# A change to a kernel

A Trainium2 kernel in raw Bass. Each change is traced through the code before it is run; then its result is given, and at the end why.

## The inputs

From the reference program:

~~~python
D_MODEL = 1024
BATCH = 1
SEQ = 512
DEPTH = 2
CHUNK = 64
N_MIXERS = 4
GROUP_W = D_MODEL // N_MIXERS
RET_HEADS = 4
RET_DIM = GROUP_W // RET_HEADS
SWA_Q_HEADS = 4
SWA_KV_HEADS = 2
SWA_DIM = GROUP_W // SWA_Q_HEADS
SWA_WINDOW = 128
SWA_PREV_CHUNKS = SWA_WINDOW // CHUNK - 1
MLA_HEADS = 4
MLA_NOPE = GROUP_W // MLA_HEADS
MLA_ROPE = MLA_NOPE // 2
MLA_V = GROUP_W // MLA_HEADS
MLA_Q_RANK = 3 * GROUP_W // 4
MLA_KV_RANK = GROUP_W // 2
QBLOCK = 128
S5_GROUP_CH = 16
S5_GROUPS = GROUP_W // S5_GROUP_CH
S5_STATE = 64
XA_HEADS = 4
XA_DIM = D_MODEL // XA_HEADS
MEM_TOKENS = 256
PEER_HEADS = 8
PEER_NKEYS = 128
PEER_EXPERTS = PEER_NKEYS * PEER_NKEYS
PEER_TOPK = 16
PEER_HALF = 128
PEER_BLOCK = 128
ROPE_THETA = 10000.0
EPS = 1e-6
NEG = -1e30
RET_COLS = 4 * RET_HEADS * RET_DIM
SWA_COLS = SWA_Q_HEADS * SWA_DIM + 2 * SWA_KV_HEADS * SWA_DIM
MLA_COLS = MLA_Q_RANK + MLA_KV_RANK + MLA_ROPE
S5_COLS = GROUP_W
N_IN = RET_COLS + SWA_COLS + MLA_COLS + S5_COLS
~~~

The reference program's inputs, by name, type and shape:

~~~text
x: float32 [1, 512, 1024]
mem: float32 [1, 256, 1024]
positions: int32 [1, 512]
g_mix: float32 [2, 1024]
w_in: float32 [2, 1024, 2144]
swa_sinks: float32 [2, 4]
swa_gq: float32 [2, 64]
swa_gk: float32 [2, 64]
mla_g_cq: float32 [2, 192]
mla_g_ckv: float32 [2, 128]
mla_w_uq: float32 [2, 192, 384]
mla_w_ukv: float32 [2, 128, 512]
mla_gq: float32 [2, 96]
mla_gk: float32 [2, 96]
s5_a_re: float32 [2, 16, 64]
s5_a_im: float32 [2, 16, 64]
s5_log_dt: float32 [2, 16]
s5_b_re: float32 [2, 16, 64, 16]
s5_b_im: float32 [2, 16, 64, 16]
s5_c_re: float32 [2, 16, 16, 64]
s5_c_im: float32 [2, 16, 16, 64]
s5_d: float32 [2, 256]
s5_w_glu: float32 [2, 256, 512]
g_out: float32 [2, 1024]
w_out: float32 [2, 1024, 1024]
g_xa: float32 [2, 1024]
g_mem: float32 [2, 1024]
xa_wq: float32 [2, 1024, 1024]
xa_wk: float32 [2, 1024, 1024]
xa_wv: float32 [2, 1024, 1024]
xa_wo: float32 [2, 1024, 1024]
xa_gq: float32 [2, 256]
xa_gk: float32 [2, 256]
g_ffn: float32 [2, 1024]
peer_wq: float32 [2, 1024, 2048]
peer_keys: float32 [2, 8, 2, 128, 128]
peer_u: float32 [2, 16384, 1024]
peer_v: float32 [2, 16384, 1024]
~~~

## The kernel

This version passes the check below. Parts that the changes do not touch are left out, as marked.

~~~python
import math
import numpy as np
import concourse.bass as bass
from concourse import mybir
from contextlib import ExitStack
F32 = mybir.dt.float32
I32 = mybir.dt.int32
U32 = mybir.dt.uint32
F32R = mybir.dt.float32r
ALU = mybir.AluOpType
ACT = mybir.ActivationFunctionType
AX = mybir.AxisListType
P = 128
DM = 1024
SEQ = 512
DEPTH = 2
CHUNK = 64
GW = 256
KT = DM // P
TT = SEQ // P
HD = 64
NH = 4
MEM = 256
MT = MEM // P
Q_RANK, KV_RANK, ROPE = 192, 128, 32
MD = HD + ROPE
XD = 256
PH, TOPK, NKEY = 8, 16, 128
EPS = 1e-6
# ... lines 30 to 39 left out
    def one(self):
        self.n += 1
        return 1
def bcast(ap, axis, n):
    v = ap.unsqueeze(axis)
    shape = list(v.shape)
    shape[axis] = n
    return v.to_broadcast(shape)
# ... lines 48 to 51 left out
    def at(self, name):
        v = self.i[name][bass.ds(self.layer, 1)]
        axes = " ".join("abcde"[:len(v.shape) - 1])
        rest = axes[2:]
        return v.rearrange(f"o {axes} -> (o a) {rest}") if rest else v.rearrange("o a -> (o a)")
# ... lines 57 to 83 left out
def rotate(e, done, tl, o1, o2, x1, x2, c, s, t1, t2):
# ... lines 85 to 87 left out
    e.tensor_tensor(o1, t1, t2, ALU.subtract).then_inc(done, tl.one())
    e.wait_ge(done, tl.n)
    e.tensor_tensor(t1, x1, s, ALU.mult).then_inc(done, tl.one())
    e.tensor_tensor(t2, x2, c, ALU.mult).then_inc(done, tl.one())
    e.wait_ge(done, tl.n)
# ... lines 93 to 114 stand in the diff
def transpose_job(e, dst, srcs, ident, pe_jobs):
    for k, s in enumerate(srcs):
        m = e.transpose(dst[0:s.shape[1], k * P:(k + 1) * P], s, ident)
    m.then_inc(pe_jobs, 1)
def matmul_job(e, dst, pairs, pe_jobs):
    for k, (lhsT, rhs) in enumerate(pairs):
        m = e.matmul(dst, lhsT, rhs, start=(k == 0), stop=(k == len(pairs) - 1))
    m.then_inc(pe_jobs, 1)
def high_part(e, n, k, dst, pe_jobs, highs):
    e.wait_ge(pe_jobs, n + 1)
    e.activation(dst, k.bank[n % 8][:, :].rearrange("p (k t) -> p k t", k=4), ACT.Copy).then_inc(highs, 1)
def low_part(e, n, k, high, dst, highs, count, freed):
    e.wait_ge(highs, count)
    e.tensor_tensor(dst, k.bank[n % 8][:, :].rearrange("p (k t) -> p k t", k=4), high.bitcast(F32), ALU.subtract).then_inc(freed, 1)
def quarter(a, t, half):
    return a[:, half * 4:half * 4 + 4, t * P:(t + 1) * P]
class Stream:
    RAW, SPLIT = 4, 4
    def __init__(self, k, name, ctx, sems, blocks):
        self.k, self.blocks = k, blocks
        self.raw = k.sb(name + "_raw", [P, self.RAW, 512], ctx=ctx)
        self.high = k.sb(name + "_high", [P, self.SPLIT, 512], F32R, ctx=ctx)
        self.low = k.sb(name + "_low", [P, self.SPLIT, 512], F32R, ctx=ctx)
        self.rounded, self.split, self.used = sems[0:3]
        self.loaded = sems[3:3 + self.RAW]
    def load(self, e):
        for i in range(KT * len(self.blocks)):
            rows, col, width, _, _ = self.blocks[i // KT]
# ... lines 143 to 151 stand in the diff
                _, _, _, first, jobs = self.blocks[old // KT]
                e.wait_ge(pe_jobs, first + jobs)
            elif old >= 0:
                e.wait_ge(self.used, old // KT * (KT - 1) + old % KT + 1)
            e.activation(self.high[:, i % self.SPLIT, 0:width], self.raw[:, i % self.RAW, 0:width], ACT.Copy).then_inc(self.rounded, 1)
    def low_block(self, e, b):
        width = self.blocks[b][2]
        for i in range(KT * b, KT * (b + 1)):
            e.wait_ge(self.rounded, i + 1)
            e.tensor_tensor(self.low[:, i % self.SPLIT, 0:width], self.raw[:, i % self.RAW, 0:width],
                            self.high[:, i % self.SPLIT, 0:width].bitcast(F32), ALU.subtract).then_inc(self.split, 1)
    def multiply(self, e, b, high, low, columns, owners, freed, pe_jobs):
        _, _, width, first, jobs = self.blocks[b]
        for j in range(jobs):
            bank_free(e, first + j, owners, freed)
        for q in range(KT):
            i = KT * b + q
            e.wait_ge(self.split, i + 1)
            for j in range(jobs):
                some = slice(j * P, (j + 1) * P)
                dst = self.k.bank[(first + j) % 8]
                for m, (ours, theirs) in enumerate(((self.high, high), (self.low, high), (self.high, low))):
                    w, a = ours[:, i % self.SPLIT, :], theirs[:, q, :]
                    if columns:
                        mm = e.matmul(dst[:, 0:a.shape[1]], w[:, some], a, start=(q == 0 and m == 0), stop=(q == KT - 1 and m == 2))
                    else:
                        mm = e.matmul(dst[:, 0:width], a[:, some], w[:, 0:width], start=(q == 0 and m == 0), stop=(q == KT - 1 and m == 2))
                if q == KT - 1:
                    mm.then_inc(pe_jobs, 1)
            if q < KT - 1:
                mm.then_inc(self.used, 1)
class Unit:
    def __init__(self, scores, nk, scale, mask, sink, values, width, out):
        self.scores, self.nk, self.scale, self.mask, self.sink = scores, nk, scale, mask, sink
        self.values, self.width, self.out = values, width, out
RING = 3
def attend_owners(units):
    owners = []
# ... lines 190 to 199 left out
def attend_tensor(e, k, units, base, owners, freed, pe_jobs, p_ring, pt_ring, p_ready):
    for s in range(len(units) + 2):
# ... lines 202 to 211 left out
        if s >= 2:
            u, n = units[s - 2], base + attend_job(units, s, 2)
            bank_free(e, n, owners, freed)
            turned = base + attend_job(units, s - 1, 1)
# ... lines 216 to 218 left out
def attend_vector(e, k, units, base, owners, done, tl, pe_jobs, vector_freed, s_ring, m, negm, sums, rsum, esink,
                  s_ready, p_ready, sink_ready):
    for s in range(len(units) + 2):
        if s < len(units):
# ... lines 223 to 227 left out
            src, dst = k.bank[n % 8][:, 0:w], s_ring[:, s % RING, 0:w]
# ... lines 229 to 252 left out
def attend_scalar(e, k, units, base, pe_jobs, scalar_freed, s_ring, p_ring, pt_ring, negm, sums, esink,
                  s_ready, p_ready, sink_ready):
    for s in range(len(units) + 1):
        if s < len(units):
# ... lines 257 to 263 left out
            e.activation(p_ring[:, s % RING, 0:w], s_ring[:, s % RING, 0:w], ACT.Exp, bias=negm[:, s:s + 1],
                         accum_out=sums[:, s:s + 1]).then_inc(p_ready, 1)
        if s >= 1:
# ... lines 267 to 271 left out
            e.activation(pt_ring[:, (s - 1) % RING, 0:w], k.bank[n % 8][:, 0:w], ACT.Copy).then_inc(scalar_freed, 1)
def projection(k, z, uT, s5):
    nc, i = k.nc, k.i
    squares_ready, to_root, rooted, rows_ready, pe_jobs, vector_freed, scalar_freed, g_loaded, \
        par_loaded, vec, dt_ready, exp_ready, adt_ready, angle_ready, sine_ready, unit_ready, pool, highs = k.sems[:18]
    owners = ["V"] * 8 + ["A"] * 18
    freed = {"V": vector_freed, "A": scalar_freed}
    blocks = Z_BLOCKS + [(Z_TOK, GW)]
    with ExitStack() as c:
        g = k.sb("g_mix", [P, DM], ctx=c)
        xn = k.sb("xn", [P, TT, DM], ctx=c)
        hh, hl = (k.sb(n, [P, KT, SEQ], F32R, ctx=c) for n in ("m_hh", "m_hl"))
        ss, ms, rs = (k.sb(n, [P, 8], ctx=c) for n in ("ss", "ms", "rs"))
        w_in = k.at("w_in").rearrange("(k p) n -> p k n", p=P)
        stream = Stream(k, "m_w", c, k.sems[18:25], [(w_in, col, n, 8 + 4 * b, 4 if b < 4 else 2) for b, (col, n) in enumerate(blocks)])
# ... lines 287 to 290 left out
        q1, q2 = (k.sb(n, [P, 8, SEQ // 2], ctx=c) for n in ("s5_q1", "s5_q2"))
        with nc.Block() as block:
            @block.sync
            def _(e):
                for name, dst in (("s5_are", are), ("s5_aim", aim), ("s5_ldt", dt)):
                    e.dma_start(dst[:, :], k.at(name)).then_inc(par_loaded, 16)
# ... lines 297 to 299 left out
            def _(e):
                e.wait_ge(par_loaded, 48)
                e.activation(dt[:, :], dt[:, :], ACT.Exp).then_inc(dt_ready, 1)
                e.wait_ge(adt_ready, 1)
                e.activation(s5.mag[:, :], adt[:, :], ACT.Exp).then_inc(exp_ready, 1)
                e.wait_ge(angle_ready, 1)
                e.activation(s5.sn[:, :], red[:, :], ACT.Sin).then_inc(sine_ready, 1)
# ... lines 307 to 316 stand in the diff
                    for t in range(TT if b < 4 else 2):
                        n = 8 + 4 * b + t
                        e.wait_ge(pe_jobs, n + 1)
                        dst = z[:, t, col:col + width] if b < 4 else uT[:, t, :]
                        e.activation(dst, k.bank[n % 8][:, 0:dst.shape[1]], ACT.Copy).then_inc(scalar_freed, 1)
            @block.vector
            def _(e):
# ... lines 324 to 331 left out
                e.sem_inc(angle_ready)
# ... lines 333 to 337 left out
                e.reciprocal(den[:, :], den[:, :]).then_inc(done, tl.one())
# ... lines 339 to 355 left out
                e.tensor_tensor(t1[:, :], t1[:, :], t2[:, :], ALU.subtract).then_inc(done, tl.one())
# ... lines 357 to 366 left out
            def _(e):
                tl = Tally()
                E = s5.E
# ... lines 370 to 377 left out
                while n < SEQ:
                    pr, pi = (bcast(pw[:, at + x, :], 2, n) for x in range(2))
                    a, b = q1[:, :, 0:n], q2[:, :, 0:n]
                    er, ei = E[:, 0, :, 0:n], E[:, 1, :, 0:n]
                    for dst, u, v, op in ((0, pr, pi, ALU.subtract), (1, pi, pr, ALU.add)):
                        e.tensor_tensor(a, er, u, ALU.mult).then_inc(pool, tl.one())
                        e.tensor_tensor(b, ei, v, ALU.mult).then_inc(pool, tl.one())
                        e.wait_ge(pool, tl.n)
                        e.tensor_tensor(E[:, dst, :, n:2 * n], a, b, op).then_inc(pool, tl.one())
                        e.wait_ge(pool, tl.n)
                    if 2 * n < SEQ:
# ... lines 389 to 394 left out
                        e.tensor_tensor(pw[:, nxt, :], a, b, ALU.subtract).then_inc(pool, tl.one())
# ... lines 396 to 403 left out
            def _(e):
                for n in range(8):
                    t, half = n // 2, n % 2
                    e.wait_ge(rows_ready, t + 1)
                    transpose_job(e, k.bank[n], [xn[:, t, (half * 4 + q) * P:(half * 4 + q + 1) * P] for q in range(4)],
                                  k.ident[:, :], pe_jobs)
                e.wait_ge(vector_freed, 8)
                for b in range(len(blocks)):
                    stream.multiply(e, b, hh, hl, b == 4, owners, freed, pe_jobs)
        k.section_ends()
# ... lines 414 to 420 stand in the diff
        cz = k.sb("s5_cz", [P, 2, 8, P], ctx=c)
# ... lines 422 to 428 stand in the diff
        with nc.Block() as block:
            @block.sync
            def _(e):
                e.dma_start(b[:, :, :, :], k.at("s5_b")).then_inc(b_loaded, 16)
# ... lines 433 to 436 left out
            def _(e):
                def input_of(j):
                    if j >= 3:
                        e.wait_ge(bu_read, j - 2)
                    for part in range(2):
                        e.matmul(k.bank[2 * (j % 3) + part][:, :], b[:, part, j, :], uT[:, j // 4, :],
                                 start=True, stop=True).then_inc(pe_jobs, 1)
                e.wait_ge(b_loaded, 16)
                input_of(0)
                input_of(1)
                e.wait_ge(c_ready, 1)
# ... lines 448 to 454 stand in the diff
                    m.then_inc(y_done, 1)
                e.wait_ge(gelu_ready, 2)
                e.wait_ge(o_loaded, 32)
                e.wait_ge(bu_read, 8)
                for t in range(TT):
# ... lines 460 to 486 stand in the diff
                    e.scalar_tensor_tensor(out=a1[:, :] if q else a2[:, :], in0=uT[:, q, :], scalar=d[:, q:q + 1],
                                           in1=k.bank[6 + q][:, :], op0=ALU.mult, op1=ALU.add).then_inc(d_ready, 1)
                for t in range(TT):
                    e.wait_ge(sig_ready, t + 1)
                    e.tensor_tensor(y[:, t, 3, :], k.bank[t][:, 0:GW], sig[:, t, :], ALU.mult).then_inc(done, tl.one())
            @block.gpsimd
            def _(e):
                tl = Tally()
                e.wait_ge(c_loaded, 16)
                zr, zi = bcast(s5.zr[:, :], 2, P), bcast(s5.zi[:, :], 2, P)
                cr, ci = cc[:, 0, :, :], cc[:, 1, :, :]
                e.tensor_tensor(q1[:, :, :], cr, zr, ALU.mult).then_inc(pool, tl.one())
                e.tensor_tensor(q2[:, :, :], ci, zi, ALU.mult).then_inc(pool, tl.one())
                e.wait_ge(pool, tl.n)
                e.tensor_tensor(cz[:, 0, :, :], q1[:, :, :], q2[:, :, :], ALU.subtract).then_inc(pool, tl.one())
                e.wait_ge(pool, tl.n)
# ... lines 503 to 532 stand in the diff
                for t in range(TT):
                    e.wait_ge(pe_jobs, 16 + t + 1)
                    e.activation(sig[:, t, :], k.bank[t][:, GW:2 * GW], ACT.Sigmoid).then_inc(sig_ready, 1)
        k.section_ends()
def retention(k, z, y):
    nc = k.nc
    m_loaded, pe_jobs, vec, rows_ready, vector_freed, scalar_freed, silu_ready, to_root, rooted = k.sems[:9]
    owners = ["A"] * 8 + ["V"] * 16 + ["A"] * 4
    freed = {"V": vector_freed, "A": scalar_freed}
    widths = [SEQ - P * j for j in range(TT)]
    starts = [sum(widths[:j]) for j in range(TT)]
    with ExitStack() as c:
# ... lines 545 to 551 left out
        mu, var, rs = (k.sb(n, [P, TT * NH], ctx=c) for n in ("r_mu", "r_var", "r_rs"))
        with nc.Block() as block:
# ... lines 554 to 557 left out
            def _(e):
# ... lines 559 to 566 left out
                e.sem_inc(rows_ready)
                e.wait_ge(m_loaded, 16)
                for n in range(8, 24):
                    h, j = (n - 8) // TT, (n - 8) % TT
                    e.wait_ge(pe_jobs, n + 1)
                    e.tensor_tensor(sm[:, h, starts[j]:starts[j] + widths[j]], k.bank[n % 8][:, 0:widths[j]],
                                    mask[:, h, 0:widths[j]], ALU.mult).then_inc(vector_freed, 1)
                e.wait_ge(scalar_freed, 12)
                e.tensor_reduce(mu[:, :], o[:, :, :], AX.X, ALU.add).then_inc(done, tl.one())
# ... lines 576 to 578 left out
                e.tensor_tensor(cen[:, :, :], o[:, :, :], bcast(mu[:, :], 2, HD), ALU.subtract).then_inc(done, tl.one())
# ... lines 580 to 582 left out
                e.tensor_reduce(var[:, :], sq[:, :, :], AX.X, ALU.add).then_inc(done, tl.one())
# ... lines 584 to 628 left out
def window_and_latent(k, z, y):
# ... lines 630 to 632 left out
    owners = ["V"] * 3 + ["A"] * 8 + ["A"] * 14
    freed = {"V": vector_freed, "A": scalar_freed}
    NW = 6
    with ExitStack() as c:
        def sb(name, shape, dt=F32):
            return k.sb("a_" + name, shape, dt, ctx=c)
        gw, gq, gk = sb("gw", [P, NW * HD]), sb("gq", [P, MD]), sb("gk", [P, MD])
# ... lines 640 to 650 left out
        st = sb("st", [P, 24])
# ... lines 652 to 675 left out
        owners = owners + attend_owners(units)
        with nc.Block() as block:
# ... lines 678 to 784 left out
            def _(e):
# ... lines 786 to 801 left out
                for n in range(17, 25):
                    e.wait_ge(pe_jobs, n + 1)
                    e.activation(mT[:, n - 17, :], k.bank[n % 8][0:MD, :], ACT.Copy).then_inc(scalar_freed, 1)
# ... lines 805 to 807 left out
            def _(e):
# ... lines 809 to 812 left out
                e.wait_ge(vector_freed, 3)
# ... lines 814 to 828 left out
                for n in range(17, 25):
                    bank_free(e, n, owners, freed)
                    h = n - 17
                    src = mq if h < NH else kf
# ... lines 833 to 836 left out
def mix_out(k, y):
    nc = k.nc
    g_loaded, squares_ready, to_root, rooted, rows_ready, pe_jobs, vector_freed, vec, highs = k.sems[:9]
    owners = ["V"] * 16
    freed = {"V": vector_freed}
    G = TT * 4
    with ExitStack() as c:
        g = k.sb("o_g", [P, DM], ctx=c)
        junk = k.sb("o_junk", [P, GW], ctx=c)
        hh, hl = (k.sb(n, [P, KT, SEQ], F32R, ctx=c) for n in ("o_hh", "o_hl"))
        yn = k.sb("o_yn", [P, G, GW], ctx=c)
        ss, ms, rs = (k.sb(n, [P, G], ctx=c) for n in ("o_ss", "o_ms", "o_rs"))
        w_out = k.at("w_out").rearrange("(k p) n -> p k n", p=P)
        stream = Stream(k, "o_w", c, k.sems[9:16], [(w_out, b * 512, 512, 8 + 4 * b, 4) for b in range(2)])
        yv = y[:, :, :, :].rearrange("p t m d -> p (t m) d")
        with nc.Block() as block:
            @block.sync
            def _(e):
                e.dma_start(g[:, :], k.at("g_out")).then_inc(g_loaded, 16)
# ... lines 856 to 871 stand in the diff
                    stream.low_block(e, b)
# ... lines 873 to 888 stand in the diff
                    b, t = (n - 8) // TT, (n - 8) % TT
                    e.wait_ge(pe_jobs, n + 1)
                    xs = k.x_sb[:, t, b * 512:(b + 1) * 512]
                    e.tensor_tensor(xs, xs, k.bank[n % 8][:, :], ALU.add).then_inc(vector_freed, 1)
            @block.tensor
            def _(e):
                for n in range(8):
                    t, half = n // 2, n % 2
                    e.wait_ge(rows_ready, 4 * t + 2 * half + 2)
                    transpose_job(e, k.bank[n], [yn[:, 4 * t + 2 * half + q // 2, (q % 2) * P:(q % 2 + 1) * P] for q in range(4)],
                                  k.ident[:, :], pe_jobs)
                e.wait_ge(vector_freed, 8)
                for b in range(2):
                    stream.multiply(e, b, hh, hl, False, owners, freed, pe_jobs)
        k.section_ends()
def cross_attention(k):
    nc = k.nc
    g_loaded, mem_loaded, squares_ready, to_root, rooted, rows_ready, pe_jobs, vector_freed, scalar_freed, vec, \
# ... lines 907 to 915 stand in the diff
        g, gm, gq, gk = sb("g", [P, DM]), sb("gm", [P, DM]), sb("gq", [P, 2]), sb("gk", [P, 2])
        mem = sb("mem", [P, MT, DM])
        xn = sb("xn", [P, tiles, DM])
        hh, hl = sb("hh", [P, KT, SEQ], F32R), sb("hl", [P, KT, SEQ], F32R)
        ss, ms, rs = sb("ss", [P, 8]), sb("ms", [P, 8]), sb("rs", [P, 8])
        mh, ml = sb("mh", [P, KT, MEM], F32R), sb("ml", [P, KT, MEM], F32R)
# ... lines 922 to 928 stand in the diff
        o_tok = q_tok
        units = [Unit([(qT[:, 2 * h + a, t * P:(t + 1) * P], kT[:, h, a, :]) for a in range(2)], MT, XD ** -0.5, None, None,
                      [v_tok[:, j, h * XD:(h + 1) * XD] for j in range(MT)], XD, o_tok[:, t, h * XD:(h + 1) * XD])
                 for t in range(TT) for h in range(NH)]
        base = len(owners)
# ... lines 934 to 950 stand in the diff
                for b in range(8):
                    stream.low_block(e, b)
# ... lines 953 to 973 stand in the diff
                    high_part(e, turn + n, k, quarter(hh, n // 2, n % 2), pe_jobs, highs)
                for b in (6, 7):
                    stream.round_block(e, b, pe_jobs)
            @block.vector
            def _(e):
# ... lines 979 to 1013 stand in the diff
                    low_part(e, turn + n, k, quarter(hh, n // 2, n % 2), quarter(hl, n // 2, n % 2), highs, n_norm + n + 1, vector_freed)
                for n in range(8):
                    b, t = n // TT, n % TT
                    at = turn + 8 + n
                    e.wait_ge(pe_jobs, at + 1)
                    xs = k.x_sb[:, t, b * 512:(b + 1) * 512]
                    e.tensor_tensor(xs, xs, k.bank[at % 8][:, :], ALU.add).then_inc(vector_freed, 1)
            @block.tensor
            def _(e):
                for n in range(n_norm):
                    t, half = n // 2, n % 2
                    bank_free(e, n, owners, freed)
# ... lines 1026 to 1044 stand in the diff
                    at = turn + n
                    bank_free(e, at, owners, freed)
                    last = base + attend_job(units, NH * t + NH - 1 + 2, 2)
                    e.wait_ge(vector_freed, owners[:last + 1].count("V"))
                    transpose_job(e, k.bank[at % 8], [o_tok[:, t, (half * 4 + q) * P:(half * 4 + q + 1) * P] for q in range(4)],
                                  k.ident[:, :], pe_jobs)
                e.wait_ge(vector_freed, owners[:turn + 8].count("V"))
# ... lines 1052 to 1054 left out
def peer_scores(k, hh_, hl_, scores):
    nc = k.nc
    g_loaded, k_loaded, squares_ready, to_root, rooted, rows_ready, pe_jobs, vector_freed, scalar_freed, vec, \
        highs, s_stored = k.sems[:12]
    owners = ["V"] * 8 + ["A"] * 32
    freed = {"V": vector_freed, "A": scalar_freed}
    HH = 2 * PH
    with ExitStack() as c:
        g = k.sb("p_g", [P, DM], ctx=c)
        s_all = k.sb("p_s", [P, TT, 2 * PH, NKEY], ctx=c)
        xn = k.sb("p_xn", [P, TT, DM], ctx=c)
        junk = k.sb("p_junk", [P, DM], ctx=c)
        ss, ms, rs = (k.sb(n, [P, 8], ctx=c) for n in ("p_ss", "p_ms", "p_rs"))
        wq = k.at("peer_wq").rearrange("(k p) n -> p k n", p=P)
        stream = Stream(k, "p_w", c, k.sems[12:19], [(wq, b * 512, 512, 8 + 4 * b, 4) for b in range(4)])
        keys = k.sb("p_keys", [P, HH, NKEY], ctx=c)
        qT = k.sb("p_qT", [P, HH, SEQ], ctx=c)
        src = [k.x_sb[:, t, :] for t in range(TT)]
        with nc.Block() as block:
            @block.sync
            def _(e):
                e.dma_start(g[:, :], k.at("g_ffn")).then_inc(g_loaded, 16)
                stream.load(e)
                e.dma_start(keys[:, :, :], k.at("peer_keys")).then_inc(k_loaded, 16)
                for t in range(TT):
                    e.wait_ge(scalar_freed, 16 + 4 * (t + 1))
                    e.dma_start(scores[t], s_all[:, t, :, :]).then_inc(s_stored, 16)
                e.wait_ge(s_stored, 16 * TT)
# ... lines 1083 to 1091 stand in the diff
                    e.wait_ge(pe_jobs, n + 1)
                    if n < 24:
                        e.activation(qT[:, n - 8, :], k.bank[n % 8][:, :], ACT.Copy).then_inc(scalar_freed, 1)
                    else:
                        t, four = (n - 24) // 4, (n - 24) % 4
                        e.activation(s_all[:, t, 4 * four:4 * four + 4, :],
                                     k.bank[n % 8][:, :].rearrange("p (h n) -> p h n", h=4), ACT.Copy).then_inc(scalar_freed, 1)
# ... lines 1099 to 1110 left out
            def _(e):
                for n in range(8):
                    t, half = n // 2, n % 2
                    e.wait_ge(rows_ready, t + 1)
                    transpose_job(e, k.bank[n], [xn[:, t, (half * 4 + q) * P:(half * 4 + q + 1) * P] for q in range(4)],
                                  k.ident[:, :], pe_jobs)
                e.wait_ge(vector_freed, 8)
# ... lines 1118 to 1120 left out
                for n in range(24, 40):
# ... lines 1122 to 1124 left out
                    for q in range(4):
                        hh = 4 * four + q
# ... lines 1127 to 1130 left out
def peer_route(k, hh_, hl_, scores, gates, acts):
    nc = k.nc
    HH = 2 * PH
    KK = PH * TOPK
    SET = 4
# ... lines 1136 to 1142 left out
    PIECES = 8
# ... lines 1144 to 1148 left out
        def sb(name, shape, dt=F32):
            return k.sb("t_" + name, shape, dt, ctx=c)
# ... lines 1151 to 1401 left out
        def sb(name, shape, dt=F32):
            return k.sb("e_" + name, shape, dt, ctx=c)
# ... lines 1404 to 1408 left out
        tiles = [(t, half) for t in range(TT) for half in range(2)]
# ... lines 1410 to 1494 left out
def trunk(nc, i, out, scratch, debug=None):
    outer = ExitStack()
    with outer:
        k = Shared(nc, i)
        def sb(name, shape, dt=F32, ctx=outer):
            return ctx.enter_context(nc.sbuf_tensor(name, shape, dt))
        k.sb = sb
        k.bank = [outer.enter_context(nc.psum_tensor(f"bank{n}", [P, 512], F32)) for n in range(8)]
        k.sems = [outer.enter_context(nc.semaphore(f"s{n}")) for n in range(26)]
        k.all_sems = range(k.sems[0].num, k.sems[-1].num + 1)
        k.x_sb = sb("x_sb", [P, TT, DM])
        k.ident = sb("ident", [P, P])
# ... lines 1507 to 1610 left out
    for part, (bp, cp) in enumerate(((a["s5_b_re"], a["s5_c_re"]), (a["s5_b_im"], a["s5_c_im"]))):
# ... lines 1612 to 1641 left out
~~~

## The check

Each version is built for the chip and then run in the instruction-level simulator with its race detector on. The run must end, and the outputs must be finite and agree with the reference within bounds. A version can fail by a data race, a semaphore race, a deadlock, NaN or inf, wrong values, a read of memory that it has not written, or a refusal by the build. The simulator fills memory that was never written with NaN and refuses most reads of bytes that still belong to an earlier tile.

## Change 1, to the kernel above

~~~diff
--- before.py
+++ after.py
@@ -93,22 +93,26 @@
     e.tensor_tensor(o2, t1, t2, ALU.add).then_inc(done, tl.one())
     e.wait_ge(done, tl.n)
 def norm_scalar(e, tiles, junk, ss, ms, squares_ready, to_root, rooted):
-    for t, src in enumerate(tiles):
+    for t in range(len(tiles) + 1):
+        if t < len(tiles):
+            if t:
+                e.wait_ge(squares_ready, t)
+            e.activation(junk, tiles[t], ACT.Square, accum_out=ss[:, t:t + 1]).then_inc(squares_ready, 1)
         if t:
-            e.wait_ge(squares_ready, t)
-        e.activation(junk, src, ACT.Square, accum_out=ss[:, t:t + 1]).then_inc(squares_ready, 1)
-    e.wait_ge(to_root, 1)
-    e.activation(ms[:, 0:len(tiles)], ms[:, 0:len(tiles)], ACT.Sqrt).then_inc(rooted, 1)
+            e.wait_ge(to_root, t)
+            e.activation(ms[:, t - 1:t], ms[:, t - 1:t], ACT.Sqrt).then_inc(rooted, 1)
 def norm_vector(e, done, tl, tiles, gains, xn, ss, ms, rs, squares_ready, to_root, rooted, rows_ready):
-    n = len(tiles)
-    e.wait_ge(squares_ready, n)
-    e.tensor_scalar(ms[:, 0:n], ss[:, 0:n], 1.0 / DM, EPS, ALU.mult, ALU.add).then_inc(to_root, 1)
-    e.wait_ge(rooted, 1)
-    e.reciprocal(rs[:, 0:n], ms[:, 0:n]).then_inc(done, tl.one())
-    e.wait_ge(done, tl.n)
-    for t, src in enumerate(tiles):
-        e.scalar_tensor_tensor(out=xn[:, t, :], in0=src, scalar=rs[:, t:t + 1], in1=gains[t], op0=ALU.mult, op1=ALU.mult)\
-         .then_inc(rows_ready, 1)
+    for t in range(len(tiles) + 1):
+        if t < len(tiles):
+            e.wait_ge(squares_ready, t + 1)
+            e.tensor_scalar(ms[:, t:t + 1], ss[:, t:t + 1], 1.0 / DM, EPS, ALU.mult, ALU.add).then_inc(to_root, 1)
+        if t:
+            at = slice(t - 1, t)
+            e.wait_ge(rooted, t)
+            e.reciprocal(rs[:, at], ms[:, at]).then_inc(done, tl.one())
+            e.wait_ge(done, tl.n)
+            e.scalar_tensor_tensor(out=xn[:, t - 1, :], in0=tiles[t - 1], scalar=rs[:, at], in1=gains[t - 1],
+                                   op0=ALU.mult, op1=ALU.mult).then_inc(rows_ready, 1)
 def bank_free(e, n, owners, freed):
     if n >= 8:
         e.wait_ge(freed[owners[n - 8]], owners[:n - 7].count(owners[n - 8]))
@@ -143,9 +147,11 @@
             if i >= self.RAW:
                 e.wait_ge(self.split, i - self.RAW + 1)
             e.dma_start(self.raw[:, i % self.RAW, 0:width], rows[:, i % KT, col:col + width]).then_inc(self.loaded[i % self.RAW], 16)
-    def round_block(self, e, b, pe_jobs):
+    def round_first(self, e, pe_jobs):
+        self.round_block(e, 0, pe_jobs, 0, self.SPLIT)
+    def round_block(self, e, b, pe_jobs, lo=0, hi=KT):
         width = self.blocks[b][2]
-        for i in range(KT * b, KT * (b + 1)):
+        for i in range(KT * b + lo, KT * b + hi):
             e.wait_ge(self.loaded[i % self.RAW], 16 * (i // self.RAW + 1))
             old = i - self.SPLIT
             if old >= 0 and old % KT == KT - 1:
@@ -307,10 +313,11 @@
                 e.activation(s5.cs[:, :], cred[:, :], ACT.Sin).then_inc(sine_ready, 1)
                 norm_scalar(e, [k.x_sb[:, t, :] for t in range(TT)], q1[:, 0:4, :].rearrange("p a b -> p (a b)"),
                             ss, ms, squares_ready, to_root, rooted)
+                stream.round_first(e, pe_jobs)
                 e.sem_inc(unit_ready)
                 for n in range(8):
                     high_part(e, n, k, quarter(hh, n // 2, n % 2), pe_jobs, highs)
-                stream.round_block(e, 0, pe_jobs)
+                stream.round_block(e, 0, pe_jobs, stream.SPLIT)
                 for b, (col, width) in enumerate(blocks):
                     if b + 1 < len(blocks):
                         stream.round_block(e, b + 1, pe_jobs)
@@ -414,7 +421,7 @@
 def s5_scan(k, uT, y, s5):
     nc = k.nc
     b_loaded, c_loaded, o_loaded, pe_jobs, vec, w_done, h_ready, bu_read, pool, c_ready, d_ready, gelu_ready, \
-        sig_ready, y_done, g_done = k.sems[:15]
+        sig_ready, y_done, g_done, cz_summed = k.sems[:16]
     with ExitStack() as c:
         b = k.sb("s5_b", [P, 2, 8, P], ctx=c)
         cc = k.sb("s5_c", [P, 2, 8, P], ctx=c)
@@ -422,7 +429,8 @@
         q1, q2 = (k.sb(n, [P, 8, P], ctx=c) for n in ("s5_cq1", "s5_cq2"))
         d = k.sb("s5_d", [P, 2], ctx=c)
         wg = k.sb("s5_wg", [P, 2, 512], ctx=c)
-        a1, a2, p1, p2 = (k.sb(n, [P, SEQ], ctx=c) for n in ("s5_a1", "s5_a2", "s5_p1", "s5_p2"))
+        a1, a2, a3, a4 = (k.sb(n, [P, SEQ], ctx=c) for n in ("s5_a1", "s5_a2", "s5_a3", "s5_a4"))
+        pr = k.sb("s5_p", [P, 2, 4, SEQ], ctx=c)
         wr, gr, hr = (k.sb(n, [P, 2, 2, SEQ], ctx=c) for n in ("s5_w", "s5_g", "s5_h"))
         yg = k.sb("s5_yg", [P, 2, SEQ], ctx=c)
         sig = k.sb("s5_sig", [P, TT, GW], ctx=c)
@@ -448,7 +456,7 @@
                 for j in range(8):
                     if j + 2 < 8:
                         input_of(j + 2)
-                    e.wait_ge(h_ready, j + 1)
+                    e.wait_ge(h_ready, 2 * j + 2)
                     for part in range(2):
                         m = e.matmul(k.bank[6 + j // 4][:, :], cz[:, part, j, :], hr[:, j % 2, part, :],
                                      start=(j % 4 == 0 and part == 0), stop=(j % 4 == 3 and part == 1))
@@ -460,27 +468,37 @@
                     matmul_job(e, k.bank[t][:, :], [(yg[:, q, t * P:(t + 1) * P], wg[:, q, :]) for q in range(2)], pe_jobs)
             @block.vector
             def _(e):
+                LAG = 1
                 tl = Tally()
                 done = vec
+                def sums_of(j):
+                    e.wait_ge(g_done, 4 * j + 4)
+                    if j >= 2:
+                        e.wait_ge(y_done, j - 1)
+                    for part, op in enumerate((ALU.subtract, ALU.add)):
+                        e.tensor_tensor(hr[:, j % 2, part, :], pr[:, j % 2, 2 * part, :], pr[:, j % 2, 2 * part + 1, :], op)\
+                         .then_inc(h_ready, 1)
                 for j in range(8):
                     e.wait_ge(pe_jobs, 2 * j + 2)
                     br, bi = (k.bank[2 * (j % 3) + part][:, :] for part in range(2))
                     er, ei = s5.E[:, 0, j, :], s5.E[:, 1, j, :]
-                    e.tensor_tensor(a1[:, :], br, er, ALU.mult).then_inc(done, tl.one())
-                    e.tensor_tensor(a2[:, :], bi, ei, ALU.mult).then_inc(done, tl.one())
+                    for out, a, b in ((a1, br, er), (a2, bi, ei), (a3, bi, er), (a4, br, ei)):
+                        m = e.tensor_tensor(out[:, :], a, b, ALU.mult)
+                        m.then_inc(done, tl.one())
                     e.wait_ge(done, tl.n)
                     e.tensor_tensor(wr[:, j % 2, 0, :], a1[:, :], a2[:, :], ALU.add).then_inc(done, tl.one())
+                    e.tensor_tensor(wr[:, j % 2, 1, :], a3[:, :], a4[:, :], ALU.subtract).then_inc(bu_read, 1)
                     e.wait_ge(done, tl.n)
-                    e.tensor_tensor(a1[:, :], bi, er, ALU.mult).then_inc(done, tl.one())
-                    e.tensor_tensor(a2[:, :], br, ei, ALU.mult).then_inc(done, tl.one())
-                    e.wait_ge(done, tl.n)
-                    e.tensor_tensor(wr[:, j % 2, 1, :], a1[:, :], a2[:, :], ALU.subtract).then_inc(bu_read, 1)
                     e.wait_ge(bu_read, j + 1)
                     if j >= 2:
-                        e.wait_ge(g_done, j - 1)
+                        e.wait_ge(g_done, 4 * (j - 1))
                     for part in range(2):
                         e.tensor_tensor_scan(gr[:, j % 2, part, :], s5.mag[:, j:j + 1].to_broadcast([P, SEQ]),
                                              wr[:, j % 2, part, :], 0.0, ALU.mult, ALU.add).then_inc(w_done, 1)
+                    if j >= LAG:
+                        sums_of(j - LAG)
+                for j in range(8 - LAG, 8):
+                    sums_of(j)
                 e.wait_ge(o_loaded, 32)
                 for q in range(2):
                     e.wait_ge(y_done, 4 * q + 4)
@@ -503,30 +521,19 @@
                 e.tensor_tensor(q1[:, :, :], cr, zi, ALU.mult).then_inc(pool, tl.one())
                 e.tensor_tensor(q2[:, :, :], ci, zr, ALU.mult).then_inc(pool, tl.one())
                 e.wait_ge(pool, tl.n)
-                e.tensor_tensor(q1[:, :, :], q1[:, :, :], q2[:, :, :], ALU.add).then_inc(pool, tl.one())
-                e.wait_ge(pool, tl.n)
-                e.tensor_scalar(cz[:, 1, :, :], q1[:, :, :], -1.0, None, ALU.mult).then_inc(pool, tl.one())
-                e.wait_ge(pool, tl.n)
-                e.sem_inc(c_ready)
+                e.tensor_tensor(q1[:, :, :], q1[:, :, :], q2[:, :, :], ALU.add).then_inc(cz_summed, 1)
                 for j in range(8):
                     er, ei = s5.E[:, 0, j, :], s5.E[:, 1, j, :]
                     g_re, g_im = gr[:, j % 2, 0, :], gr[:, j % 2, 1, :]
                     e.wait_ge(w_done, 2 * j + 2)
                     if j >= 2:
-                        e.wait_ge(y_done, j - 1)
-                    e.tensor_tensor(p1[:, :], g_re, er, ALU.mult).then_inc(pool, tl.one())
-                    e.tensor_tensor(p2[:, :], g_im, ei, ALU.mult).then_inc(pool, tl.one())
-                    e.wait_ge(pool, tl.n)
-                    e.tensor_tensor(hr[:, j % 2, 0, :], p1[:, :], p2[:, :], ALU.subtract).then_inc(pool, tl.one())
-                    e.wait_ge(pool, tl.n)
-                    e.tensor_tensor(p1[:, :], g_re, ei, ALU.mult).then_inc(pool, tl.one())
-                    e.tensor_tensor(p2[:, :], g_im, er, ALU.mult).then_inc(pool, tl.one())
-                    e.wait_ge(pool, tl.n)
-                    e.sem_inc(g_done)
-                    e.tensor_tensor(hr[:, j % 2, 1, :], p1[:, :], p2[:, :], ALU.add).then_inc(h_ready, 1)
-                    e.wait_ge(h_ready, j + 1)
+                        e.wait_ge(h_ready, 2 * (j - 1))
+                    for n, (a, b) in enumerate(((g_re, er), (g_im, ei), (g_re, ei), (g_im, er))):
+                        e.tensor_tensor(pr[:, j % 2, n, :], a, b, ALU.mult).then_inc(g_done, 1)
             @block.scalar
             def _(e):
+                e.wait_ge(cz_summed, 1)
+                e.activation(cz[:, 1, :, :], q1[:, :, :], ACT.Copy, scale=-1.0).then_inc(c_ready, 1)
                 for q in range(2):
                     e.wait_ge(d_ready, q + 1)
                     e.activation(yg[:, q, :], a1[:, :] if q else a2[:, :], ACT.Gelu_apprx_tanh).then_inc(gelu_ready, 1)
@@ -856,16 +863,21 @@
                 stream.load(e)
             @block.scalar
             def _(e):
-                for n in range(G):
-                    if n:
-                        e.wait_ge(squares_ready, n)
-                    e.activation(junk[:, :], yv[:, n, :], ACT.Square, accum_out=ss[:, n:n + 1]).then_inc(squares_ready, 1)
-                e.wait_ge(to_root, 1)
-                e.activation(ms[:, :], ms[:, :], ACT.Sqrt).then_inc(rooted, 1)
+                for t in range(TT + 1):
+                    if t < TT:
+                        for n in range(4 * t, 4 * t + 4):
+                            if n:
+                                e.wait_ge(squares_ready, n)
+                            e.activation(junk[:, :], yv[:, n, :], ACT.Square, accum_out=ss[:, n:n + 1]).then_inc(squares_ready, 1)
+                    if t:
+                        at = slice(4 * t - 4, 4 * t)
+                        e.wait_ge(to_root, t)
+                        e.activation(ms[:, at], ms[:, at], ACT.Sqrt).then_inc(rooted, 1)
+                stream.round_first(e, pe_jobs)
                 for n in range(8):
                     high_part(e, n, k, quarter(hh, n // 2, n % 2), pe_jobs, highs)
-                for b in range(2):
-                    stream.round_block(e, b, pe_jobs)
+                stream.round_block(e, 0, pe_jobs, stream.SPLIT)
+                stream.round_block(e, 1, pe_jobs)
             @block.gpsimd
             def _(e):
                 for b in range(2):
@@ -873,16 +885,21 @@
             @block.vector
             def _(e):
                 tl = Tally()
-                e.wait_ge(squares_ready, G)
-                e.tensor_scalar(ms[:, :], ss[:, :], 1.0 / GW, EPS, ALU.mult, ALU.add).then_inc(to_root, 1)
-                e.wait_ge(rooted, 1)
-                e.reciprocal(rs[:, :], ms[:, :]).then_inc(vec, tl.one())
-                e.wait_ge(vec, tl.n)
                 e.wait_ge(g_loaded, 16)
-                for n in range(G):
-                    m = n % 4
-                    e.scalar_tensor_tensor(out=yn[:, n, :], in0=yv[:, n, :], scalar=rs[:, n:n + 1], in1=g[:, m * GW:(m + 1) * GW],
-                                           op0=ALU.mult, op1=ALU.mult).then_inc(rows_ready, 1)
+                for t in range(TT + 1):
+                    if t < TT:
+                        at = slice(4 * t, 4 * t + 4)
+                        e.wait_ge(squares_ready, 4 * t + 4)
+                        e.tensor_scalar(ms[:, at], ss[:, at], 1.0 / GW, EPS, ALU.mult, ALU.add).then_inc(to_root, 1)
+                    if t:
+                        at = slice(4 * t - 4, 4 * t)
+                        e.wait_ge(rooted, t)
+                        e.reciprocal(rs[:, at], ms[:, at]).then_inc(vec, tl.one())
+                        e.wait_ge(vec, tl.n)
+                        for m in range(4):
+                            n = 4 * (t - 1) + m
+                            e.scalar_tensor_tensor(out=yn[:, n, :], in0=yv[:, n, :], scalar=rs[:, n:n + 1], in1=g[:, m * GW:(m + 1) * GW],
+                                                   op0=ALU.mult, op1=ALU.mult).then_inc(rows_ready, 1)
                 for n in range(8):
                     low_part(e, n, k, quarter(hh, n // 2, n % 2), quarter(hl, n // 2, n % 2), highs, n + 1, vector_freed)
                 for n in range(8, 16):
@@ -907,9 +924,13 @@
         s_ready, p_ready, sink_ready, q_root, q_rooted, heads_ready, highs = k.sems[:17]
     tiles = MT + TT
     n_norm = 2 * tiles
-    owners = ["V"] * n_norm + ["A"] * (4 + 4 + 8) + ["V"] * (4 + 8)
+    owners = ["V"] * n_norm + ["A"] * (2 * TT + 2 * MT) + ["V"] * 8 + ["A"] * (2 * MT) + ["V"] * NH
     freed = {"V": vector_freed, "A": scalar_freed}
-    proj, heads = n_norm, n_norm + 16
+    q_first = n_norm
+    k_first = q_first + 2 * TT
+    q_heads = k_first + 2 * MT
+    v_first = q_heads + 8
+    k_heads = v_first + 2 * MT
     with ExitStack() as c:
         def sb(name, shape, dt=F32):
             return k.sb("x_" + name, shape, dt, ctx=c)
@@ -922,7 +943,7 @@
         q_tok = sb("q", [P, TT, DM])
         k_tok, v_tok = sb("k", [P, MT, DM]), sb("v", [P, MT, DM])
         kT = sb("kT", [P, NH, 2, MEM])
-        qT = xn[:, MT:tiles, :].rearrange("p t (a n) -> p (t a) n", a=2)
+        qT = xn[:, 0:TT, :].rearrange("p t (a n) -> p (t a) n", a=2)
         st, qr = sb("st", [P, 24]), sb("qr", [P, 24])
         s_ring, p_ring, pt_ring = (sb(n, [P, RING, MEM]) for n in ("sr", "pr", "ptr"))
         m, negm, sums, rsum, esink = (sb(n, [P, 16]) for n in ("m", "negm", "sums", "rsum", "esink"))
@@ -934,17 +955,20 @@
         owners = owners + attend_owners(units)
         turn = len(owners)
         owners = owners + ["V"] * 16
-        src = [mem[:, t, :] for t in range(MT)] + [k.x_sb[:, t, :] for t in range(TT)]
-        firsts = [proj, proj + 2, proj + 4, proj + 6, proj + 8, proj + 12, turn + 8, turn + 12]
+        src = [k.x_sb[:, t, :] for t in range(TT)] + [mem[:, t, :] for t in range(MT)]
+        gains = [g[:, :]] * TT + [gm[:, :]] * MT
+        turned = [quarter(hh, t, half) for t in range(TT) for half in range(2)] + [quarter(mh, t, half) for t in range(MT) for half in range(2)]
+        turned_low = [quarter(hl, t, half) for t in range(TT) for half in range(2)] + [quarter(ml, t, half) for t in range(MT) for half in range(2)]
+        firsts = [q_first, q_first + TT, k_first, k_first + MT, v_first, v_first + MT, turn + 8, turn + 12]
         stream = Stream(k, "x_w", c, k.sems[17:24],
-                        [(k.at(("xa_wk", "xa_wv", "xa_wq", "xa_wo")[b // 2]).rearrange("(k p) n -> p k n", p=P), b % 2 * 512, 512,
-                          firsts[b], MT if b < 4 else TT) for b in range(8)])
+                        [(k.at(("xa_wq", "xa_wk", "xa_wv", "xa_wo")[b // 2]).rearrange("(k p) n -> p k n", p=P), b % 2 * 512, 512,
+                          firsts[b], MT if 2 <= b < 6 else TT) for b in range(8)])
         with nc.Block() as block:
             @block.sync
             def _(e):
-                e.dma_start(mem[:, :, :], k.i["mem"][0].rearrange("(t p) d -> p t d", p=P)).then_inc(mem_loaded, 16)
                 for name, dst in (("g_xa", g), ("g_mem", gm), ("xa_gq", gq), ("xa_gk", gk)):
                     e.dma_start(dst[:, :], k.at(name)).then_inc(g_loaded, 16)
+                e.dma_start(mem[:, :, :], k.i["mem"][0].rearrange("(t p) d -> p t d", p=P)).then_inc(mem_loaded, 16)
                 stream.load(e)
             @block.gpsimd
             def _(e):
@@ -953,21 +977,25 @@
             @block.scalar
             def _(e):
                 e.wait_ge(mem_loaded, 16)
-                norm_scalar(e, src, q_tok[:, 0, :], ss, ms, squares_ready, to_root, rooted)
+                norm_scalar(e, src, v_tok[:, 0, :], ss, ms, squares_ready, to_root, rooted)
+                stream.round_first(e, pe_jobs)
                 for n in range(n_norm):
-                    t, half = n // 2, n % 2
-                    high_part(e, n, k, quarter(mh, t, half) if t < MT else quarter(hh, t - MT, half), pe_jobs, highs)
-                stream.round_block(e, 0, pe_jobs)
+                    high_part(e, n, k, turned[n], pe_jobs, highs)
+                stream.round_block(e, 0, pe_jobs, stream.SPLIT)
                 for b in range(6):
                     if b < 5:
                         stream.round_block(e, b + 1, pe_jobs)
-                    for t in range(MT if b < 4 else TT):
+                    if b == 4:
+                        e.wait_ge(q_root, 2)
+                        e.activation(st[:, 16:24], st[:, 16:24], ACT.Sqrt).then_inc(q_rooted, 1)
+                    for t in range(MT if b >= 2 else TT):
                         n = firsts[b] + t
                         e.wait_ge(pe_jobs, n + 1)
-                        dst = (k_tok, v_tok, q_tok)[b // 2][:, t, (b % 2) * 512:(b % 2 + 1) * 512]
+                        dst = (q_tok, k_tok, v_tok)[b // 2][:, t, (b % 2) * 512:(b % 2 + 1) * 512]
                         e.activation(dst, k.bank[n % 8][:, :], ACT.Copy).then_inc(scalar_freed, 1)
-                e.wait_ge(q_root, 1)
-                e.activation(st[:, :], st[:, :], ACT.Sqrt).then_inc(q_rooted, 1)
+                    if b == 2:
+                        e.wait_ge(q_root, 1)
+                        e.activation(st[:, 0:16], st[:, 0:16], ACT.Sqrt).then_inc(q_rooted, 1)
                 attend_scalar(e, k, units, base, pe_jobs, scalar_freed, s_ring, p_ring, pt_ring, negm, sums, esink,
                               s_ready, p_ready, sink_ready)
                 for n in range(8):
@@ -979,35 +1007,41 @@
                 tl = Tally()
                 done = vec
                 e.wait_ge(g_loaded, 64)
-                norm_vector(e, done, tl, src, [gm[:, :]] * MT + [g[:, :]] * TT, xn, ss, ms, rs, squares_ready, to_root, rooted, rows_ready)
+                norm_vector(e, done, tl, src, gains, xn, ss, ms, rs, squares_ready, to_root, rooted, rows_ready)
                 for n in range(n_norm):
-                    t, half = n // 2, n % 2
-                    (h, l), tt = ((mh, ml), t) if t < MT else ((hh, hl), t - MT)
-                    low_part(e, n, k, quarter(h, tt, half), quarter(l, tt, half), highs, n + 1, vector_freed)
-                e.wait_ge(scalar_freed, 4)
-                for n, (tok, t) in enumerate([(k_tok, t) for t in range(MT)] + [(q_tok, t) for t in range(TT)]):
-                    if n == MT:
-                        e.wait_ge(scalar_freed, 16)
+                    low_part(e, n, k, turned[n], turned_low[n], highs, n + 1, vector_freed)
+                def head_squares(tok, tiles, at):
+                    for t in range(tiles):
+                        e.wait_ge(done, tl.n)
+                        e.tensor_tensor(xn[:, TT, :], tok[:, t, :], tok[:, t, :], ALU.mult).then_inc(done, tl.one())
+                        e.wait_ge(done, tl.n)
+                        e.tensor_reduce(st[:, at + NH * t:at + NH * (t + 1)], xn[:, TT, :].rearrange("p (h d) -> p h d", h=NH),
+                                        AX.X, ALU.add).then_inc(done, tl.one())
                     e.wait_ge(done, tl.n)
-                    e.tensor_tensor(xn[:, 0, :], tok[:, t, :], tok[:, t, :], ALU.mult).then_inc(done, tl.one())
+                    some = slice(at, at + NH * tiles)
+                    e.tensor_scalar(st[:, some], st[:, some], 1.0 / XD, EPS, ALU.mult, ALU.add).then_inc(q_root, 1)
+                def head_norm(tok, tiles, at, count):
+                    some = slice(at, at + NH * tiles)
+                    e.wait_ge(q_rooted, count)
+                    e.reciprocal(qr[:, some], st[:, some]).then_inc(done, tl.one())
                     e.wait_ge(done, tl.n)
-                    e.tensor_reduce(st[:, 4 * n:4 * n + 4], xn[:, 0, :].rearrange("p (h d) -> p h d", h=NH), AX.X, ALU.add).then_inc(done, tl.one())
-                e.wait_ge(done, tl.n)
-                e.tensor_scalar(st[:, :], st[:, :], 1.0 / XD, EPS, ALU.mult, ALU.add).then_inc(q_root, 1)
-                e.wait_ge(q_rooted, 1)
-                e.reciprocal(qr[:, :], st[:, :]).then_inc(done, tl.one())
-                e.wait_ge(done, tl.n)
-                for n, (tok, t) in enumerate([(k_tok, t) for t in range(MT)] + [(q_tok, t) for t in range(TT)]):
-                    v = tok[:, t, :].rearrange("p (h d) -> p h d", h=NH)
-                    e.tensor_tensor(v, v, bcast(qr[:, 4 * n:4 * n + 4], 2, XD), ALU.mult).then_inc(heads_ready, 1)
-                for n in range(12):
-                    e.wait_ge(pe_jobs, heads + n + 1)
-                    src_bank = k.bank[(heads + n) % 8]
-                    if n < 4:
-                        e.tensor_tensor(kT[:, n, :, :], src_bank[:, :].rearrange("p (a n) -> p a n", a=2), bcast(gk[:, :], 2, MEM),
-                                        ALU.mult).then_inc(vector_freed, 1)
-                    else:
-                        e.tensor_scalar(qT[:, n - 4, :], src_bank[:, :], gq[:, n % 2:n % 2 + 1], None, ALU.mult).then_inc(vector_freed, 1)
+                    for t in range(tiles):
+                        v = tok[:, t, :].rearrange("p (h d) -> p h d", h=NH)
+                        e.tensor_tensor(v, v, bcast(qr[:, at + NH * t:at + NH * (t + 1)], 2, XD), ALU.mult).then_inc(heads_ready, 1)
+                e.wait_ge(scalar_freed, 2 * TT)
+                head_squares(q_tok, TT, 0)
+                head_norm(q_tok, TT, 0, 1)
+                e.wait_ge(scalar_freed, 2 * TT + 2 * MT)
+                head_squares(k_tok, MT, NH * TT)
+                for n in range(8):
+                    e.wait_ge(pe_jobs, q_heads + n + 1)
+                    e.tensor_scalar(qT[:, n, :], k.bank[(q_heads + n) % 8][:, :], gq[:, n % 2:n % 2 + 1], None, ALU.mult)\
+                     .then_inc(vector_freed, 1)
+                head_norm(k_tok, MT, NH * TT, 2)
+                for n in range(NH):
+                    e.wait_ge(pe_jobs, k_heads + n + 1)
+                    e.tensor_tensor(kT[:, n, :, :], k.bank[(k_heads + n) % 8][:, :].rearrange("p (a n) -> p a n", a=2),
+                                    bcast(gk[:, :], 2, MEM), ALU.mult).then_inc(vector_freed, 1)
                 attend_vector(e, k, units, base, owners, done, tl, pe_jobs, vector_freed, s_ring, m, negm, sums, rsum,
                               esink, s_ready, p_ready, sink_ready)
                 for n in range(8):
@@ -1026,19 +1060,23 @@
                     e.wait_ge(rows_ready, t + 1)
                     transpose_job(e, k.bank[n % 8], [xn[:, t, (half * 4 + q) * P:(half * 4 + q + 1) * P] for q in range(4)],
                                   k.ident[:, :], pe_jobs)
+                e.wait_ge(vector_freed, n_norm)
                 for b in range(6):
-                    e.wait_ge(vector_freed, 2 * MT if b < 4 else n_norm)
-                    stream.multiply(e, b, mh if b < 4 else hh, ml if b < 4 else hl, False, owners, freed, pe_jobs)
-                for n in range(12):
-                    at = heads + n
-                    bank_free(e, at, owners, freed)
-                    e.wait_ge(heads_ready, MT if n < 4 else MT + TT)
-                    if n < 4:
-                        srcs = [k_tok[:, t, n * XD + a * P:n * XD + (a + 1) * P] for a in range(2) for t in range(MT)]
-                    else:
-                        srcs = [q_tok[:, t, (n - 4) * P:(n - 3) * P] for t in range(TT)]
-                    transpose_job(e, k.bank[at % 8], srcs, k.ident[:, :], pe_jobs)
-                e.wait_ge(vector_freed, n_norm + 12)
+                    h, l = (hh, hl) if b < 2 else (mh, ml)
+                    stream.multiply(e, b, h, l, False, owners, freed, pe_jobs)
+                    if b == 3:
+                        e.wait_ge(heads_ready, TT)
+                        for n in range(8):
+                            bank_free(e, q_heads + n, owners, freed)
+                            transpose_job(e, k.bank[(q_heads + n) % 8], [q_tok[:, t, n * P:(n + 1) * P] for t in range(TT)],
+                                          k.ident[:, :], pe_jobs)
+                e.wait_ge(heads_ready, TT + MT)
+                for n in range(NH):
+                    bank_free(e, k_heads + n, owners, freed)
+                    transpose_job(e, k.bank[(k_heads + n) % 8],
+                                  [k_tok[:, t, n * XD + a * P:n * XD + (a + 1) * P] for a in range(2) for t in range(MT)],
+                                  k.ident[:, :], pe_jobs)
+                e.wait_ge(vector_freed, n_norm + 8 + NH)
                 attend_tensor(e, k, units, base, owners, freed, pe_jobs, p_ring, pt_ring, p_ready)
                 for n in range(8):
                     t, half = n // 2, n % 2
@@ -1083,9 +1121,10 @@
             @block.scalar
             def _(e):
                 norm_scalar(e, src, junk[:, :], ss, ms, squares_ready, to_root, rooted)
+                stream.round_first(e, pe_jobs)
                 for n in range(8):
                     high_part(e, n, k, quarter(hh_, n // 2, n % 2), pe_jobs, highs)
-                stream.round_block(e, 0, pe_jobs)
+                stream.round_block(e, 0, pe_jobs, stream.SPLIT)
                 for n in range(8, 40):
                     if n < 20 and n % 4 == 0:
                         stream.round_block(e, (n - 8) // 4 + 1, pe_jobs)
~~~

### Trace

1. The hunks, in order.
 - `norm_scalar`/`norm_vector` become per tile: `ms`, `rs`, `to_root`, `rooted`.
 - `round_block` gains `lo`, `hi`; `round_first` rounds the first 4 slices before the high parts.
 - `projection` calls `round_first` before `sem_inc(unit_ready)`.
 - `s5_scan`: new semaphore `cz_summed`, buffers `a3`, `a4`, `pr`; the sums move to Vector one trip late; `cz[:, 1]` moves to Scalar.
 - `mix_out`: norm in four groups, early rounding.
 - `cross_attention`: order becomes q, k, q heads, v, k heads; `owners`, `firsts`, `src`, `qT` and the two square roots change.
 - `peer_scores`: early rounding.

2. Norm. Scalar issues square t, then waits `to_root` t and roots `ms[:, t-1:t]`. Vector waits `squares_ready` t+1, writes `ms[:, t:t+1]`, then waits `rooted` t. At t=0 neither waits on the other beyond the first square. At the last trip, t=4 (6 in cross attention), Scalar waits for the final `to_root`, which follows the final square. Could `junk` be reused too early? That final wait covers all squares, so `unit_ready` still comes after the last write to `q1`.

3. Early rounding. `round_first` takes i=0..3 with old = -4..-1, so only `self.loaded` is waited for. The load loop waits on `split` only from i=4. The rest runs i=4..7 with old=0..3 and waits `used` 1..4 from block 0, as a full call would. No new dependency arises in projection, `mix_out` or `peer_scores`.

4. `s5_scan` counts. At j=2 the products wait for `h_ready` 2, so sums 0 have finished reading `pr` slot 0. The scan at j=2 waits `g_done` 4, so `gr` slot 0 has been read. `sums_of(2)` waits `y_done` 1, so `hr` slot 0 has been consumed. `wr` slot 0 is rewritten at j=2 after `sums_of(0)` waited for `g_done` 4, which followed `w_done` 2. The last sum, j=7, waits `g_done` 32, and there are 8×4 increments. Does PE starve Vector? Input j+1 is issued at PE step j-1, whose `bu_read` j-1 is already met, so the loop advances.

5. `cz`, space. `cz[:, 0]` is waited for through `pool` before `q1` is rewritten, and Scalar follows `cz_summed`, so `c_ready` covers both parts. Scalar may read and write SBUF and takes an immediate scale. Net growth is 16 KiB. Printed buffers of the section come to about 92 KiB, and the x, y, z, E and `uT` holdings to roughly 98 KiB; 190 KiB lies below the approximately 208 KiB that the Trainium skill's SBUF page gives as usable, though unseen buffers are not counted.

6. `mix_out`. Groups of four: `squares_ready` 4t+4 precedes `ms[:, at]`, `rooted` t precedes the reciprocal, and `vec` precedes the reads of `rs`. Vector's write of group t+1 and Scalar's root of group t touch different columns.

7. Cross attention job numbers. n_norm=12, q_first=12, k_first=20, q_heads=24, v_first=32, k_heads=36, base=40. PE order is b0 (12-15), b1 (16-19), b2 (20,21), b3 (22,23), q heads (24-31), b4 (32,33), b5 (34,35), k heads (36-39). The numbering is consistent. Owners: 0-11 V, 12-23 A, 24-31 V, 32-35 A, 36-39 V. `qT` overlays `xn` tiles 0-3 and the scratch uses tile 4; all twelve transposes are finished by then, through `highs`.

8. Scalar's loop, early trips. b=0 rounds block 1, then copies 12-15. Block 1 needs banks of jobs 8-11, freed by Vector, so it moves. b=1 rounds block 2, whose jobs 20, 21 need `scalar_freed` 1 and 2, present. It then copies 16-19 (total 8). b=2 rounds block 3; jobs 22, 23 need counts 3 and 4, present. It copies 20, 21 (total 10), then waits `q_root` 1, which Vector reaches from `scalar_freed` 8. The root is issued.

9. Trip b=3 starts with `stream.round_block(e, b + 1, pe_jobs)`, that is block 4, i=32..39, before the copies of jobs 22 and 23. i=32..34 wait on block 3's `used`; i=35 has old=31 and waits `pe_jobs` 24, reachable. At i=36, old=32, and the wait is `self.used, old // KT * (KT - 1) + old % KT + 1` = 4*7+0+1 = 29. Blocks 0-3 increment `used` seven times each, 28 in all. The 29th comes from block 4's q=0.

10. Can PE reach block 4? After `if b == 3:` it waits `heads_ready` 4, given by `head_norm(q_tok...)`, which is met. Then `bank_free(e, q_heads + n, ...)`: for n=6, job 30, owners[22] is "A" and `owners[:23].count("A")` is 11. `scalar_freed` stands at 10. The eleventh increment is the copy of job 22, which is behind the stopped `round_block(4)` on Scalar.

11. Is there another source for either count? `used` is incremented only in `multiply` of this stream, and in this part of the program `scalar_freed` is incremented next by job 22's copy. Vector cannot help: after `head_norm` it waits `scalar_freed` 2*4+2*2=12, also behind those copies. PE therefore sits at bank 6 needing 11 while Scalar sits at i=36 needing 29. The old order multiplied every block in succession, so nothing stood between block 3's end and block 4's start.

12. `peer_scores` comes later and only splits the rounding.

13. Ranking. The norm, S5 and `mix_out` changes hold on the printed lines. The cycle of steps 9 and 10 depends on counts, not timing, so every schedule meets it in the first layer's cross attention. The forecast is a deadlock between Scalar, stopped in rounding block 4, and PE, stopped at the seventh q-head transpose.

Verdict before the run: it deadlocks (chance of passing: 3 in 100).

### Result

The version deadlocked.

~~~text
DeadlockException: Deadlock detected!
simulate(): machine quiescent with 34 timeline(s) still parked — deadlock:
  core 0 I-4272: parked on SemWait { wait: SyncWait { sync_type: semaphore, id: 118, ant_name: Some("s18"), wait_mode: sem_ge_imm, wait_value: Some(37), wait_reg: None }, receive_overhead_ns: 0 }
  core 0 I-4394: parked on SemWait { wait: SyncWait { sync_type: semaphore, id: 117, ant_name: Some("s17"), wait_mode: sem_ge_imm, wait_value: Some(37), wait_reg: None }, receive_overhead_ns: 35 }
  core 0 I-4627: parked on SemWait { wait: SyncWait { sync_type: semaphore, id: 119, ant_name: Some("s19"), wait_mode: sem_ge_imm, wait_value: Some(29), wait_reg: None }, receive_overhead_ns: 8 }
[cut]
~~~

## Trying a fix

Steps 9 and 10 found it. I-4627's s19 at 29 is Scalar's `used` wait. s17 at 37 is `low_block` on `rounded`, s18 at 37 `load` on `split`; PE's line is cut. Copies of jobs 22 and 23 must precede rounding block 4.

~~~diff
--- before.py
+++ after.py
@@ -984,5 +984,5 @@
                 stream.round_block(e, 0, pe_jobs, stream.SPLIT)
                 for b in range(6):
-                    if b < 5:
+                    if b < 5 and b != 3:
                         stream.round_block(e, b + 1, pe_jobs)
                     if b == 4:
@@ -997,4 +997,6 @@
                         e.wait_ge(q_root, 1)
                         e.activation(st[:, 0:16], st[:, 0:16], ACT.Sqrt).then_inc(q_rooted, 1)
+                    if b == 3:
+                        stream.round_block(e, b + 1, pe_jobs)
                 attend_scalar(e, k, units, base, pe_jobs, scalar_freed, s_ring, p_ring, pt_ring, negm, sums, esink,
                               s_ready, p_ready, sink_ready)
~~~

Block 3 is rounded at b=2, so jobs 22 and 23 finish and their copies raise `scalar_freed` to 12. PE passes job 31, Vector frees the q heads, and block 4 raises `used` to 29. At b=4, block 5 needs only banks freed by Vector, and `q_root` 2 precedes the q-head drains. No count, semaphore or buffer changes. A race or space fault hidden behind the deadlock remains the main risk. Chance of passing: 88 in 100.

The patched version passed the check.

The run shows that the cycle is gone and that the check finds no later fault behind it; the patched version was not run on a chip. The patch cures the fault and keeps the new job order. It gives up rounding i = 32 to 35 ahead of the copies of jobs 22 and 23. Only i = 36 to 39 have to follow those copies, so "must precede rounding block 4" asks for more than the fault needs. Trip b == 4 may still round block 5 first, since jobs 34 and 35 take banks that Vector frees.

## Why change 1 failed

The rule, from the code: a wait cannot be met by an increment that is queued, through a cycle of engines, behind that same wait. Before the change, Scalar could round a whole block ahead of its copies because the banks of the next multiply were freed by Vector's low parts or by Scalar's copies of earlier trips, and no transposes stood between blocks 3 and 4. A chip would hang too (not run): the Trainium skill's debugging page lists unsatisfiable semaphore waits as a cause.

The trace in hindsight. The forecast was right. Steps 9 and 10 decided it, and both of their counts hold when recounted. The last sentence of step 11 overstates: the old loop did have a wait before block 4, `e.wait_ge(vector_freed, 2 * MT if b < 4 else n_norm)`, but Vector's low parts, which follow Scalar's high parts, meet it without any copy of Scalar's loop over the blocks, so the forecast is unaffected. Step 3's "No new dependency arises" overstates too: Scalar's high parts now stand behind its waits for the first four loads. In `mix_out` and `peer_scores` the printed lines let those loads go ahead without the high parts. The message confirms Scalar's side. PE's stop at job 30 remains derived from the code, since its wait falls in the cut text. Step 5's total did not count buffers in left-out lines, as the trace said; the simulator starting settles that this version was built. The patched version keeps the S5, norm and `mix_out` changes and passes the check.

To carry over. When other jobs are inserted between blocks of a ring-fed multiply, recount each wait of the engine that both refills the ring and frees the banks: a refill that waits for the multiply behind the inserted jobs must not precede the bank copies that those jobs need.
